# A change to a kernel

A Trainium2 kernel in Tile for eight cores. Each change is traced through the code before it is run; then its result is given, and at the end why.

## The inputs

From the reference program:

~~~python
D_MODEL = 1024
BATCH = 1
SEQ = 1024
DEPTH = 1
HEAD_DIM = 64
H_HGRN = 4
H_GLA = 6
H_RWKV = 6
W_HGRN = H_HGRN * HEAD_DIM
W_GLA = H_GLA * HEAD_DIM
W_RWKV = H_RWKV * HEAD_DIM
MIX_WIDTH = W_HGRN + W_GLA + W_RWKV
GLA_GATE_RANK = 16
GLA_GATE_NORMALIZER = 16.0
RWKV_DECAY_RANK = 64
RWKV_ICLR_RANK = 64
RWKV_GATE_RANK = 128
RWKV_GN_EPS = 64e-5
N_HGRN_COLS = 4 * W_HGRN
N_GLA_COLS = 4 * W_GLA + GLA_GATE_RANK
N_RWKV_COLS = 3 * W_RWKV + RWKV_DECAY_RANK + RWKV_ICLR_RANK + RWKV_GATE_RANK
N_IN = N_HGRN_COLS + N_GLA_COLS + N_RWKV_COLS
RWKV_SPLITS = [W_RWKV, 2 * W_RWKV, 3 * W_RWKV, 3 * W_RWKV + RWKV_DECAY_RANK,
               3 * W_RWKV + RWKV_DECAY_RANK + RWKV_ICLR_RANK]
D_FF = 4 * D_MODEL
CHUNK = 64
LN_EPS = 1e-5
RMS_EPS = 1e-5
F_MIN = 1e-30
DEEPNORM_ALPHA = (2.0 * DEPTH) ** 0.25
DEEPNORM_BETA = (8.0 * DEPTH) ** -0.25
kernel_name = "hybrid_hgrn2_gla_rwkv7_deepnorm_adaln"
_first_inputs = setup_float32
_narrow_inputs = setup_float32
~~~

The reference program's inputs, by name, type and shape, before any split over the cores:

~~~text
x: bfloat16 [1, 1024, 1024]
c: bfloat16 [1, 1024]
hgrn_lb_logits: bfloat16 [1, 256]
ada_w: bfloat16 [1, 1024, 6144]
ada_b: bfloat16 [1, 6144]
w_in: bfloat16 [1, 1024, 3984]
hgrn_norm_g: bfloat16 [1, 256]
gla_alpha_up: bfloat16 [1, 16, 384]
gla_alpha_b: bfloat16 [1, 384]
gla_norm_g: bfloat16 [1, 384]
rwkv_mu: bfloat16 [1, 1408]
rwkv_w0: bfloat16 [1, 384]
rwkv_w_up: bfloat16 [1, 64, 384]
rwkv_a0: bfloat16 [1, 384]
rwkv_a_up: bfloat16 [1, 64, 384]
rwkv_g_up: bfloat16 [1, 128, 384]
rwkv_k_k: bfloat16 [1, 384]
rwkv_k_a: bfloat16 [1, 384]
rwkv_r_k: bfloat16 [1, 6, 64]
rwkv_gn_g: bfloat16 [1, 384]
rwkv_gn_b: bfloat16 [1, 384]
w_out: bfloat16 [1, 1024, 1024]
ln1_g: bfloat16 [1, 1024]
ln1_b: bfloat16 [1, 1024]
mlp_w_up: bfloat16 [1, 1024, 4096]
mlp_w_down: bfloat16 [1, 4096, 1024]
ln2_g: bfloat16 [1, 1024]
ln2_b: bfloat16 [1, 1024]
~~~

## The kernel

This version passes the check below.

~~~python
import contextlib
import numpy as np
import ml_dtypes
import concourse.bass as bass
from concourse import mybir
from concourse.libnrt import PhysicalAddress, get_dma_mask_from_physical, logical_to_physical_core_id
from concourse.kernels.custom_comms.mesh import tile_mesh_allgather_device
F32 = mybir.dt.float32
BF = mybir.dt.bfloat16
A = mybir.AluOpType
AF = mybir.ActivationFunctionType
AX = mybir.AxisListType
G8 = [list(range(8))]
ALPHA = 2.0 ** 0.25
P = 128
def input_shard_spec():
    return {}
def _level_mask(h):
    s = np.arange(P)[:, None]
    t = np.arange(P)[None, :]
    return ((s // h) % 2 == 0) & ((t // h) % 2 == 1) & (s // (2 * h) == t // (2 * h))
def _diag_mask(g):
    s = np.arange(P)[:, None]
    t = np.arange(P)[None, :]
    return (s // g == t // g) & (s <= t)
def _consts():
    s = np.arange(P)[:, None]
    t = np.arange(P)[None, :]
    first = [np.eye(P), (s // 64 == t // 64)]
    rest = [s <= t, s < t]
    for l in range(7):
        m = _level_mask(1 << l).T.reshape(P, -1, 2, 1 << l)[:, :, 0, :].reshape(P, 64)
        rest.append(m)
    on = np.ones((64, 64))
    for g, ms in ((16, (_level_mask(32), _level_mask(16))), (64, ())):
        d = _diag_mask(g)[0:64, 0:64]
        rest += [np.concatenate([m[0:64, 0:64]] * 2, 0) for m in (_diag_mask(g),) + ms]
        rest.append(np.concatenate([on, d], 0))
    rest.append(np.eye(P) - (s // 64 == t // 64) / 64.0)
    f = np.concatenate([np.asarray(m, np.float32) for m in first], 1)
    r = np.concatenate([np.asarray(m, np.float32) for m in rest], 1)
    tbl = np.zeros((8, P, 10), np.float32)
    for pid in range(8):
        tbl[pid, :, 0:8] = (np.arange(8) < pid)[None, :]
        tbl[pid, :, 8] = float(pid > 0)
        if pid > 0:
            tbl[pid, pid - 1, 9] = 1.0
    return f.astype(ml_dtypes.bfloat16), r.astype(ml_dtypes.bfloat16), tbl
NSLOT = 9
MH = 2 * P + 7 * 64
MG = MH + 4 * 64
MC = MG + 2 * 64
NMK = MC + P
LNEXP = "natural_log_exp_and_others"
def kernel(tc, ins, outs):
    nc = tc.nc
    V, S, PE, PL = nc.vector, nc.scalar, nc.tensor, nc.gpsimd
    out = outs[0]
    cf, cr, tblnp = _consts()
    cf_d = nc.inline_tensor(cf, name="cfirst")
    cr_d = nc.inline_tensor(cr, name="crest")
    tbl_d = nc.inline_tensor(tblnp, name="ctbl")
    pid = nc.partition_id()
    st = contextlib.ExitStack()
    cp = st.enter_context(tc.sbuf_pool(name="cp", bufs=1))
    wp = st.enter_context(tc.sbuf_pool(name="wp", bufs=NSLOT))
    ps = st.enter_context(tc.psum_pool(name="ps", bufs=1))
    acc = st.enter_context(tc.psum_pool(name="acc", bufs=1))
    mixs = contextlib.ExitStack()
    mp = mixs.enter_context(tc.sbuf_pool(name="mp", bufs=1))
    def T(pool, shape, dt, name, tag=None, bufs=None):
        kw = {}
        if tag is not None:
            kw["tag"] = tag
        if bufs is not None:
            kw["bufs"] = bufs
        return pool.tile(shape, dt, name=name, **kw)
    def F3(name, shape=None, g=""):
        return T(mp, shape or [P, 3, P], F32, name, "f384" + g, 3)
    def B3(name, shape=None, g=""):
        return T(mp, shape or [P, 3, P], BF, name, "b384" + g, 2)
    def PS(shape, name, dt=F32, g=False):
        return ps.tile(shape, dt, name=name, tag="psg" if g else "psr", bufs=2 if g else 4)
    def after(later, *earlier):
        for e in earlier:
            tc.add_manual_dep(later.ins, e.ins.name, mybir.DependencyInfo(mybir.DependencyClass.NoSync, mybir.DependencyReason.SCHED_ONLY), reason="table order")
    fl = lambda t: t.rearrange("p a b -> p (a b)")
    def dep(later, earlier):
        tc.add_manual_dep(later.ins, earlier.ins.name, mybir.DependencyInfo(mybir.DependencyClass.Sync, mybir.DependencyReason.DATA), reason="dma order")
    def warm_pe(n, src, w=512):
        t = ps.tile([P, 512], F32, name="pwm", tag="psr", bufs=4)
        for _ in range(n):
            PE.matmul(t[:, 0:w], ident, src, start=True, stop=True)
    sync = nc.sync
    wdmas = []
    def wslot(name):
        return wp.tile([P, 4096], BF, name=name, tag="w")
    def wdma(o, i, after=None):
        d = sync.dma_start(out=o, in_=i)
        if len(wdmas) >= 2:
            dep(d, wdmas[-2])
        if after is not None:
            dep(d, after)
        wdmas.append(d)
        return d
    def load_cols(w, c0, n, name, after=None):
        t = wslot(name)
        v = t[:, 0:8 * n].rearrange("p (k n) -> p k n", k=8)
        wdma(v, w[:, c0:c0 + n].rearrange("(k p) n -> p k n", p=P), after)
        return v
    w_in = ins["w_in"][0]
    crow = T(mp, [8, P], BF, "crow")
    cst = T(cp, [P, 2 * P], BF, "cst")
    xt = T(cp, [P, 1024], BF, "xt")
    xlast = T(mp, [8, 1024], BF, "xlast")
    tbl = T(cp, [P, 10], F32, "tbl")
    prow = T(mp, [36, P], BF, "prow")
    prow2 = T(mp, [48, P], BF, "prow2")
    lw_ = T(mp, [65, 384], BF, "lw_")
    la_ = T(mp, [65, 384], BF, "la_")
    aup = T(mp, [17, 384], BF, "aup")
    gup = T(mp, [P, 384], BF, "gup")
    mk = T(mp, [P, NMK], BF, "mk")
    warm = T(cp, [P, 1], F32, "warm")
    lnb = T(cp, [P, 1], F32, "lnb")
    zr = T(cp, [1, 640], BF, "zr")
    V.memset(warm[:], 0.0)
    eps1 = T(cp, [P, 1], F32, "eps1")
    eps64 = T(cp, [P, 1], F32, "eps64")
    V.memset(eps1[:], 1e-5)
    V.memset(eps64[:], 64e-5)
    V.memset(lnb[:], float(10 * np.log(2.0)))
    V.memset(zr[:], 0.0)
    S.activation(warm[:], warm[:], AF.Tanh)
    sync.dma_start(out=crow[:], in_=ins["c"][0].rearrange("(b p) -> b p", p=P))
    sync.dma_start(out=cst[:], in_=cf_d[:])
    ada1 = wslot("ada1")[:, 0:2048].rearrange("p (k n) -> p k n", k=8)
    nc.scalar.dma_start(out=ada1, in_=ins["ada_w"][0, :, bass.ds(pid * 256, 256)].rearrange("(k p) n -> p k n", p=P))
    sync.dma_start(out=xt[:], in_=ins["x"][0, bass.ds(pid * P, P), :])
    RB = 2576
    sync.dma_start(out=prow2[:], in_=ins["ada_b"][0].rearrange("(b p) -> b p", p=P))
    sync.dma_start(out=xlast[:], in_=ins["x"][0].rearrange("(c q) d -> c q d", q=P)[:, P - 1, :])
    sync.dma_start(out=tbl[:], in_=tbl_d[bass.ds(pid, 1)].rearrange("a p c -> (a p) c"))
    w_hx = load_cols(w_in, RB + 1152, 256, "w_hx")
    rows = [("rwkv_mu", 0, 11), ("rwkv_k_k", 11, 3), ("rwkv_k_a", 14, 3), ("rwkv_r_k", 17, 3),
            ("ln1_g", 20, 8), ("ln1_b", 28, 8)]
    for nm, r0, n in rows:
        src = ins[nm][0]
        if nm == "rwkv_r_k":
            src = src.flatten()
        sync.dma_start(out=prow[r0:r0 + n, :], in_=src.rearrange("(b p) -> b p", p=P))
    ident = cst[:, 0:P]
    bones = cst[:, P:2 * P]
    Ut = T(mp, [P, 7, 6, P], BF, "Ut", "big")
    PL.memset(Ut[:, 0:4], 0.0)
    pc_ = PS([P, 8], "pc_", BF)
    PE.transpose(pc_[:], crow[:], ident[0:8, 0:8])
    cf32 = T(mp, [P, 8], F32, "cf32")
    V.tensor_copy(cf32[:], pc_[:])
    cth = T(mp, [P, 8], F32, "cth")
    S.activation(cth[:], cf32[:], AF.Tanh, scale=0.5)
    cact0 = T(mp, [P, 8], F32, "cact0")
    V.scalar_tensor_tensor(cact0[:], cth[:], 1.0, cf32[:], A.add, A.mult)
    cact = T(cp, [P, 8], BF, "cact")
    V.tensor_scalar(cact[:], cact0[:], 0.5, None, A.mult)
    pm1 = PS([P, 2], "pm1")
    for j in range(2):
        for k in range(8):
            PE.matmul(pm1[:, j:j + 1], ada1[:, k, j * P:(j + 1) * P], cact[:, k:k + 1], start=(k == 0), stop=(k == 7))
    m1 = T(cp, [P, 2], F32, "m1")
    m1c = V.tensor_copy(m1[:], pm1[:])
    m1all = T(cp, [P, 8, 2], F32, "m1all")
    tile_mesh_allgather_device(tc, m1all[:], m1[:], "R p f -> S p R f", replica_groups=G8)
    w_k = load_cols(w_in, RB + 384, 384, "w_k", m1c)
    sync.dma_start(out=lw_[0:64, :], in_=ins["rwkv_w_up"][0])
    sync.dma_start(out=lw_[64:65, :], in_=ins["rwkv_w0"][0:1, :])
    sync.dma_start(out=la_[0:64, :], in_=ins["rwkv_a_up"][0])
    sync.dma_start(out=la_[64:65, :], in_=ins["rwkv_a0"][0:1, :])
    w_r = load_cols(w_in, RB, 384, "w_r")
    w_v = load_cols(w_in, RB + 768, 384, "w_v")
    sync.dma_start(out=gup[:], in_=ins["rwkv_g_up"][0])
    sync.dma_start(out=aup[0:16, :], in_=ins["gla_alpha_up"][0])
    sync.dma_start(out=aup[16:17, :], in_=ins["gla_alpha_b"][0:1, :])
    wdma(mk[:], cr_d[:])
    w_gr = load_cols(w_in, 1024 + 1152, 400, "w_gr")
    w_hi = load_cols(w_in, 512, 512, "w_hi")
    w_hq = load_cols(w_in, 0, 512, "w_hq")
    bcp = T(cp, [P, 1408], BF, "bcp")
    boff = {}
    o0 = 0
    for nm in ("hgrn_norm_g", "gla_norm_g", "rwkv_gn_g", "rwkv_gn_b"):
        n = ins[nm].shape[-1]
        boff[nm] = bcp[:, o0:o0 + n]
        sync.dma_start(out=boff[nm], in_=ins[nm][0:1, :].to_broadcast([P, n]))
        o0 += n
    ada2 = wslot("ada2")[:].rearrange("p (k n) -> p k n", k=8)
    wdma(ada2, ins["ada_w"][0, :, bass.ds(pid * 512 + 2048, 512)].rearrange("(k p) n -> p k n", p=P))
    w_gk = load_cols(w_in, 1024 + 384, 384, "w_gk")
    w_gv = load_cols(w_in, 1024 + 768, 384, "w_gv")
    w_gq = load_cols(w_in, 1024, 384, "w_gq")
    wo = [load_cols(ins["w_out"][0], n * 512, 512, "w_o") for n in range(2)]
    PL.memset(Ut[:, 4:7], 0.0)
    Sb = T(mp, [P, 3, P], BF, "Sb")
    PL.memset(Sb[:], 0.0)
    Sw = T(mp, [P, 5, P], BF, "Sw")
    PL.memset(Sw[:], 0.0)
    rst = T(cp, [P, 3, P], F32, "rst")
    PL.memset(rst[:], 1.0)
    PL.memset(rst[:, :, 0:1], 0.0)
    th = T(mp, [65, P], BF, "th")
    PL.memset(th[64:65, :], 1.0)
    hax = T(mp, [65, P], BF, "hax")
    PL.memset(hax[64:65, :], 1.0)
    idc = T(mp, [P, 64], BF, "idc")
    PL.tensor_tensor(idc[:], ident[:, 0:64], ident[:, 64:128], A.add)
    X = T(mp, [P, 6, P], BF, "X")
    XT = T(mp, [P, 6, P], BF, "XT")
    idb = ident.unsqueeze(1).to_broadcast([P, 6, P])
    PL.tensor_copy(X[:], idb)
    PL.tensor_copy(XT[:], idb)
    pp2 = PS([P, 48], "pp2", BF)
    PE.transpose(pp2[:], prow2[:], ident[0:48, 0:48])
    adab = T(cp, [P, 48], F32, "adab")
    V.tensor_copy(adab[:], pp2[:])
    pp = PS([P, 36], "pp", BF)
    PE.transpose(pp[:], prow[:], ident[0:36, 0:36])
    prm = T(cp, [P, 36], F32, "prm")
    V.tensor_copy(prm[:], pp[:])
    mu = prm[:, 0:11]
    omu = T(cp, [P, 11], F32, "omu")
    V.tensor_scalar(omu[:], mu, -1.0, 1.0, A.mult, A.add)
    omka = T(cp, [P, 3], F32, "omka")
    V.tensor_scalar(omka[:], prm[:, 14:17], -1.0, 1.0, A.mult, A.add)
    px = [PS([P, 4, P], "px", BF), PS([P, 4, P], "px", BF)]
    for k in range(8):
        PE.transpose(px[k % 2][:, k // 2, :], xt[:, k * P:(k + 1) * P], ident)
    sel = T(mp, [8, 1], BF, "sel")
    V.tensor_copy(sel[:], tbl[0:8, 9:10])
    ph = PS([P, 8], "ph")
    for k in range(8):
        PE.matmul(ph[:, k:k + 1], xlast[:, k * P:(k + 1) * P], sel[:], start=True, stop=True)
    warm_pe(8, Ut[:, 0, 0:4, :])
    mod = T(cp, [P, 48], F32, "mod")
    V.tensor_tensor(mod[:, 0:16], m1all[:].rearrange("p a b -> p (a b)"), adab[:, 0:16], A.add)
    s1p = T(cp, [P, 8], F32, "s1p")
    V.tensor_scalar(s1p[:], mod[:, 8:16], 1.0, None, A.add)
    sh1 = mod[:, 0:8]
    hT2 = [T(mp, [P, 4, 129], BF, "hT%d" % i) for i in range(2)]
    hT = lambda k: hT2[k % 2][:, k // 2, :]
    hp = T(mp, [P, 8], F32, "hp")
    V.tensor_tensor(hp[:], ph[:], s1p[:], A.mult)
    V.tensor_tensor(hp[:], hp[:], sh1, A.add)
    for i in range(2):
        V.tensor_scalar(hT2[i][:, :, 0], hp[:, i:8:2], tbl[:, 8:9], None, A.mult)
    for k in range(8):
        o_, i_ = hT(k)[:, 1:129], px[k % 2][:, k // 2, :]
        if k % 2:
            S.activation(o_, i_, AF.Identity, scale=s1p[:, k:k + 1], bias=sh1[:, k:k + 1])
        else:
            V.tensor_scalar(o_, i_, s1p[:, k:k + 1], sh1[:, k:k + 1], A.mult, A.add)
    def zero_bank(dst):
        n = dst.shape[-1]
        PE.matmul(dst, zr[:, 512:640], zr[:, 0:n], start=True, stop=False, skip_group_check=True)
    oa = [acc.tile([P, 512], F32, name="oa%d" % i) for i in range(2)]
    zero_bank(oa[0][:])
    zero_bank(oa[1][:])
    def oacc(head, lhsT, rhs, w=64):
        c0 = head * 64
        b, o = divmod(c0, 512)
        assert o + w <= 512
        PE.matmul(oa[b][:, o:o + w], lhsT, rhs, start=False, stop=False, skip_group_check=True)
    def zfm(w, c0, n, name, halo):
        nb = n // P
        q = 129 if halo else P
        t = PS([P, 3 if halo else 4, q], name, g=not halo)
        for b in range(nb):
            for k in range(8):
                PE.matmul(t[:, b, :], w[:, k, c0 + b * P:c0 + (b + 1) * P], hT(k)[:, 129 - q:129], start=(k == 0), stop=(k == 7))
        return t
    def ztm(w, c0, n, name):
        t = PS([P, 512], name, g=True)
        for k in range(8):
            PE.matmul(t[:, 0:n], hT(k)[:, 1:129], w[:, k, c0:c0 + n], start=(k == 0), stop=(k == 7))
        return t
    sh = {}
    def shift_mix(z, nb, r0, name, tag):
        t1 = T(mp, [P, 3, P], F32, name + "_t", "smt", 2)
        o = T(mp, [P, nb, P], BF, name, tag)
        for b in range(nb):
            S.activation(t1[:, b, :], z[:, b, 1:129], AF.Copy, scale=omu[:, r0 + b:r0 + b + 1])
        for b in range(nb):
            V.scalar_tensor_tensor(o[:, b, :], z[:, b, 0:128], mu[:, r0 + b:r0 + b + 1], t1[:, b, :], A.mult, A.add)
        return o
    def rwkv():
        zx = zfm(w_hx, 0, 256, "zx", True)
        hx = shift_mix(zx, 2, 9, "hx", "hx")
        S.activation(th[0:64, :], hx[0:64, 0, :], AF.Tanh)
        V.tensor_copy(hax[0:64, :], hx[64:128, 0, :])
        sg = F3("sg", [P, P])
        pw = PS([P, 3, P], "pw")
        pa = PS([P, 3, P], "pa")
        zk = zfm(w_k, 0, 384, "zk", True)
        for b in range(3):
            PE.matmul(pw[:, b, :], lw_[:, b * P:(b + 1) * P], th[:], start=True, stop=True)
        for b in range(3):
            PE.matmul(pa[:, b, :], la_[:, b * P:(b + 1) * P], hax[:], start=True, stop=True)
        zrr = zfm(w_r, 0, 384, "zrr", True)
        km = shift_mix(zk, 3, 3, "km", "A1")
        kkr = T(mp, [P, 3, P], BF, "kkr", "A2")
        ksq = B3("ksq")
        rm = shift_mix(zrr, 3, 0, "rm", "rm")
        zv = zfm(w_v, 0, 384, "zv", True)
        for b in range(3):
            V.tensor_scalar(kkr[:, b, :], km[:, b, :], prm[:, 11 + b:12 + b], None, A.mult)
        V.tensor_tensor(ksq[:], kkr[:], kkr[:], A.mult)
        pss = PS([P, 3, P], "pss")
        PE.matmul(pss[:], bones, ksq[:], start=True, stop=True)
        tw = F3("tw")
        ta = B3("ta")
        t1_ = S.activation(tw[:], pw[:], AF.Tanh, scale=0.5)
        t2_ = S.activation(sg[:], hx[:, 1, :], AF.Tanh, scale=0.5)
        t3_ = S.activation(ta[:], pa[:], AF.Tanh, scale=0.5)
        pl1 = S.preload_act_table_set(LNEXP)
        after(pl1, t1_, t2_, t3_)
        vm = shift_mix(zv, 3, 6, "vm", "vm")
        sgb = T(mp, [P, P], BF, "sgb")
        PL.tensor_scalar(sgb[:], sg[:], 0.5, 0.5, A.mult, A.add)
        DC = 0.5 * float(np.exp(-0.5))
        lw = F3("lw")
        V.tensor_scalar(lw[:], tw[:], 1.0, -DC, A.add, A.mult)
        kss = F3("kss")
        V.tensor_scalar(kss[:], pss[:], 1e-24, None, A.max)
        bb = T(mp, [P, 3, P], F32, "bb", "B1")
        V.tensor_tensor_scan(fl(bb[:]), fl(rst[:]), fl(lw[:]), 0.0, A.mult, A.add)
        krs = B3("krs")
        ln1_ = S.activation(kss[:], kss[:], AF.Ln, scale=float(2 ** 20))
        after(ln1_, pl1)
        sh["pl1"], sh["ln1"] = pl1, S.activation(krs[:], kss[:], AF.Exp, scale=-0.5, bias=lnb[:])
        dd = T(mp, [P, 3, P], F32, "dd", "B2")
        V.tensor_tensor(dd[:], bb[:], bb[:, :, 63:64].to_broadcast([P, 3, P]), A.subtract)
        ai = T(mp, [P, 3, P], BF, "ai", "A9")
        V.tensor_scalar(ai[:], ta[:], 0.5, 0.5, A.mult, A.add)
        E1x = T(mp, [P, 3, 130], BF, "E1x", "A6")
        E1 = E1x[:, :, 2:130]
        E1p = E1x[:, :, 1:129]
        E2 = T(mp, [P, 3, P], BF, "E2", "A5")
        S.activation(E1, dd[:], AF.Exp)
        S.activation(E1x[:, :, 1], bb[:, :, 63], AF.Exp, scale=-1.0)
        S.activation(E2[:], dd[:], AF.Exp, scale=-1.0)
        kk = T(mp, [P, 3, P], BF, "kk", "A3")
        V.tensor_tensor(kk[:], kkr[:], krs[:], A.mult)
        AR = T(mp, [P, 3, 2, P], BF, "AR")
        Bh = T(mp, [P, 3, P], BF, "Bh", "A7")
        Kh = T(mp, [P, 3, P], BF, "Kh", "A8")
        kn = T(mp, [P, 3, P], BF, "kn")
        for b in range(3):
            V.tensor_scalar(kn[:, b, :], ai[:, b, :], prm[:, 14 + b:15 + b], omka[:, b:b + 1], A.mult, A.add)
        V.tensor_tensor(Bh[:], kk[:], ai[:], A.mult)
        V.tensor_tensor(kn[:], kn[:], km[:], A.mult)
        V.scalar_tensor_tensor(AR[:, :, 0, :], kk[:], -1.0, E1p, A.mult, A.mult)
        V.tensor_tensor(Bh[:], Bh[:], E2[:], A.mult)
        V.tensor_tensor(AR[:, :, 1, :], rm[:], E1, A.mult)
        V.tensor_tensor(Kh[:], kn[:], E2[:], A.mult)
        Gm = T(mp, [P, 6, 512], BF, "Gm")
        for h in range(6):
            b, r = h // 2, 64 * (h % 2)
            pg = PS([P, 512], "pg")
            rhs = AR[r:r + 64, b, :, :].rearrange("p a b -> p (a b)")
            PE.matmul(pg[:, 0:256], Bh[r:r + 64, b, :], rhs, start=True, stop=True)
            PE.matmul(pg[:, 256:512], Kh[r:r + 64, b, :], rhs, start=True, stop=True)
            S.copy(Gm[:, h, :].rearrange("p (a b) -> p a b", b=P)[:, 0:4:3, :], pg[:].rearrange("p (a b) -> p a b", b=P)[:, 0:4:3, :])
            V.tensor_tensor(Gm[:, h, 128:384], pg[:, 128:384], mk[:, 0:256], A.mult)
            PL.tensor_tensor(Gm[:, h, 384:512], Gm[:, h, 384:512], mk[:, 0:P], A.mult)
        yield
        D1 = T(mp, [P, 3], F32, "D1")
        D2 = T(mp, [P, 3], F32, "D2")
        Pd = T(mp, [P, 3], F32, "Pd")
        S.activation(D2[:], dd[:, :, 127], AF.Exp)
        S.activation(D1[:], bb[:, :, 63], AF.Exp)
        S.activation(Pd[:], bb[:, :, 127], AF.Exp)
        ARs = T(mp, [P, 3, 2, P], BF, "ARs")
        for b in range(3):
            S.activation(ARs[:, b], AR[:, b], AF.Copy, scale=D1[:, b:b + 1])
        BKe = T(mp, [P, 2, 3, P], BF, "BKe")
        for b in range(3):
            PL.tensor_scalar(BKe[:, 0, b, :], Bh[:, b, :], D2[:, b:b + 1], None, A.mult)
            bke = PL.tensor_scalar(BKe[:, 1, b, :], Kh[:, b, :], D2[:, b:b + 1], None, A.mult)
        tb = T(mp, [P, 3, P], BF, "tb")
        after(PL.tensor_tensor(tb[:], rm[:], kn[:], A.mult), bke)
        for b in range(3):
            PL.tensor_scalar(tb[:, b, :], tb[:, b, :], prm[:, 17 + b:18 + b], None, A.mult)
        dP = T(mp, [P, 3, 64], F32, "dP")
        for b in range(3):
            PL.tensor_scalar(dP[:, b, :], idc[:], Pd[:, b:b + 1], None, A.mult)
        ZA = T(mp, [P, 6, P], BF, "ZA")
        vt = T(mp, [P, 6, 64], BF, "vt")
        BKt = T(mp, [P, 2, 384], BF, "BKt")
        def half(t, l, odd):
            return t.rearrange("p a (c two w) -> p a c two w", two=2, w=1 << l)[:, :, :, odd, :]
        def tm_copies():
            pt1 = PS([P, 3, P], "pt1", BF)
            pvc = PS([P, 3, P], "pvc")
            for b in range(3):
                PE.transpose(pt1[:, b, :], ARs[:, b, 0, :], ident)
                PE.matmul(pvc[:, b, :], vm[:, b, :], mk[:, MC:MC + P], start=True, stop=True)
            S.copy(ZA[:, :, 64:128], pt1[:].rearrange("p a (h k) -> p (a h) k", h=2))
            S.copy(vt[:].rearrange("p h k -> p (h k)"), fl(pvc[:]))
        def tm_copies2():
            pt2 = PS([P, 6, P], "pt2", BF)
            for b in range(3):
                PE.transpose(pt2[:, b, :], BKe[:, 0, b, :], ident)
                PE.transpose(pt2[:, 3 + b, :], BKe[:, 1, b, :], ident)
            S.copy(BKt[:].rearrange("p a b -> p (a b)"), fl(pt2[:]))
            pz = PS([P, 6, 64], "pz")
            for h in range(6):
                PE.matmul(pz[:, h, :], Gm[:, h, 256:384], vt[:, h, :], start=True, stop=True)
            S.copy(ZA[:, :, 0:64], pz[:])
        for l in range(0, 7):
            h = 1 << l
            cw = lambda t: t.rearrange("p a (c w) -> p a c w", w=h)
            m = mk[:, 2 * P + 64 * l:2 * P + 64 * l + 64].unsqueeze(1).to_broadcast([P, 3, 64])
            for g in range(2):
                hs = slice(3 * g, 3 * g + 3)
                pu = PS([P, 3, 64], "pu")
                for j in range(3):
                    PE.matmul(pu[:, j, :], Gm[:, 3 * g + j, 0:128], half(X[:, hs], l, 0)[:, j], start=True, stop=True)
                ue = half(Ut[:, l, hs, :], l, 0)
                V.tensor_tensor(ue, cw(pu[:]), cw(m), A.mult)
                if l < 6:
                    pxx = PS([P, 3, 64], "pxx")
                    for j in range(3):
                        PE.matmul(pxx[:, j, :], ident, half(X[:, hs], l, 0)[:, j], start=True, stop=False)
                        PE.matmul(pxx[:, j, :], XT[:, 3 * g + j, :], ue[:, j], start=False, stop=True)
                pxt = PS([P, 3, 64], "pxt")
                for j in range(3):
                    PE.matmul(pxt[:, j, :], Ut[:, l, 3 * g + j, :], half(XT[:, hs], l, 1)[:, j], start=True, stop=True)
                if l < 6:
                    S.copy(half(X[:, hs], l, 0), cw(pxx[:]))
                xo = half(XT[:, hs], l, 1)
                V.tensor_tensor(xo, xo, cw(pxt[:]), A.add)
                yield
            if l == 2:
                tm_copies()
            if l == 4:
                tm_copies2()
        SA0 = T(mp, [P, 6, 64], BF, "SA0")
        Wt = T(mp, [P, 6, 64], BF, "Wt")
        for g in range(2):
            psw = PS([P, 3, P], "psw")
            for j in range(3):
                PE.matmul(psw[:, j, :], XT[:, 3 * g + j, :], ZA[:, 3 * g + j, :], start=True, stop=True)
            V.tensor_copy(Wt[:, 3 * g:3 * g + 3, :], psw[:, :, 64:128])
            S.copy(SA0[:, 3 * g:3 * g + 3, :], psw[:, :, 0:64])
        XR = T(mp, [P, 3, 2, 64], BF, "XR")
        pmm = PS([P, 3, P], "pmm")
        for b in range(3):
            PE.matmul(pmm[:, b, :], Wt[:, 2 * b:2 * b + 2, :].rearrange("p h k -> p (h k)"), BKt[:, 0, b * P:(b + 1) * P], start=True, stop=True)
        puu = PS([P, 3, P], "puu")
        for b in range(3):
            vp = vt[:, 2 * b:2 * b + 2, :].rearrange("p h k -> p (h k)")
            sp = SA0[:, 2 * b:2 * b + 2, :].rearrange("p h k -> p (h k)")
            PE.matmul(puu[:, b, :], BKt[:, 1, b * P:(b + 1) * P], vp, start=True, stop=False)
            PE.matmul(puu[:, b, :], BKt[:, 0, b * P:(b + 1) * P], sp, start=False, stop=True)
        for r in (0, 64):
            V.tensor_tensor(XR[r:r + 64, :, 0, :], pmm[r:r + 64, :, r:r + 64], dP[r:r + 64], A.add)
        for r in (0, 64):
            S.copy(XR[r:r + 64, :, 1, :], puu[r:r + 64, :, r:r + 64])
        XRall = T(mp, [P, 8, 384], BF, "XRall")
        tile_mesh_allgather_device(tc, XRall[:], XR[:].rearrange("p a c b -> p (a c b)"), "R p f -> S p R f", replica_groups=G8, stream="r")
        yield
        pq = PS([P, 3, P], "pq")
        PE.matmul(pq[:], ident, ARs[:, :, 1, :], start=True, stop=False, skip_group_check=True)
        for h in range(6):
            b, r = h // 2, 64 * (h % 2)
            PE.matmul(pq[r:r + 64, b, :], Wt[:, h, :], Gm[:, h, 128:256], start=False, stop=False, skip_group_check=True)
        Qt = T(mp, [P, 3, P], BF, "Qt")
        S.copy(Qt[:], pq[:])
        sh["Qt"] = Qt
        for h in range(6):
            oacc(10 + h, Gm[:, h, 384:512], vt[:, h, :])
            oacc(10 + h, Gm[:, h, 128:256], SA0[:, h, :])
        def bonus():
            pbn = PS([P, 6], "pbn")
            for b in range(3):
                PE.matmul(pbn[:, 2 * b:2 * b + 2], tb[:, b, :], bones[:, 0:P:64], start=True, stop=True)
            bon = T(mp, [P, 6], F32, "bon")
            V.tensor_copy(bon[:], pbn[:])
            pgt = PS([P, 384], "pgt")
            PE.matmul(pgt[:], sgb[:], gup[:], start=True, stop=True)
            gtt = B3("gtt", [P, 384])
            S.copy(gtt[:], pgt[:])
            gadd = T(mp, [P, 384], BF, "gadd")
            pbv = PS([P, 3, P], "pbv", BF)
            for b in range(3):
                PE.transpose(pbv[:, b, :], vm[:, b, :], ident)
            yield
            V.tensor_tensor(gadd[:].rearrange("p (h k) -> p h k", h=6), pbv[:].rearrange("p a (h k) -> p (a h) k", h=2), bon[:].unsqueeze(2).to_broadcast([P, 6, 64]), A.mult)
            yield
            V.tensor_tensor(gadd[:], gadd[:], boff["rwkv_gn_b"], A.add)
            yield
            V.tensor_tensor(gadd[:], gadd[:], gtt[:], A.mult)
            V.tensor_tensor(gmr[:, 640:1024], boff["rwkv_gn_g"], gtt[:], A.mult)
            sh["gadd"] = gadd
        sh["bonus"] = bonus()
        yield
        xr = XRall[:].rearrange("p c (a t b) -> p c a t b", a=3, t=2)
        sh["gate"] = S.copy(Sall[:, 1], xr[:, 0, :, 1, :])
        for c in range(1, 7):
            for r in (0, 64):
                psn = PS([P, 3, 64], "psn")
                PE.matmul(psn[r:r + 64], ident[r:r + 64, r:r + 64], xr[r:r + 64, c, :, 1, :], start=True, stop=False, skip_group_check=True)
                for b in range(3):
                    PE.matmul(psn[r:r + 64, b, :], xr[r:r + 64, c, b, 0, :], Sall[r:r + 64, c, b, :], start=False, stop=False, skip_group_check=True)
                S.copy(Sall[r:r + 64, c + 1], psn[r:r + 64])
            warm_pe(sh["fill"], xt[:, 0:P], P)
            yield
    def rwkv_fin():
        for r in (0, 64):
            (V.tensor_copy if r == 0 else S.copy)(Sb[r:r + 64, :, r:r + 64], Sall[r:r + 64, bass.ds(pid, 1), :, :].rearrange("p o a b -> p (o a) b"))
        for b in range(3):
            oacc(10 + 2 * b, sh["Qt"][:, b, :], Sb[:, b, :], w=P)
    rst8 = T(cp, [P, 5, 8], F32, "rst8")
    PL.memset(rst8[:], 1.0)
    PL.memset(rst8[:, :, 0:1], 0.0)
    Sall = T(mp, [P, 8, 3, 64], BF, "Sall")
    PL.memset(Sall[:, 0], 0.0)
    XG = T(mp, [P, 330], BF, "XG")
    bend = T(mp, [P, 5], F32, "bend")
    gmr = T(mp, [P, 1024], BF, "gmr")
    qins = {}
    def logsig(src, n, name):
        au = F3(name + "_a", [P, n, P], "g")
        S.activation(au[:], src, AF.Abs)
        S.activation(au[:], au[:], AF.Exp, scale=-1.0)
        after(S.activation(au[:], au[:], AF.Ln, bias=1.0), sh["pl3"])
        V.scalar_tensor_tensor(fl(au[:]), fl(src), 0.0, fl(au[:]), A.min, A.subtract)
        return au
    def gla(name, n, q, k, lg, ls, vtok, head0, pair0, levels, g, m0):
        A_ = lambda i: ("A%d" % i) if name == "g" else None
        nl = len(levels)
        b = T(mp, [P, n, P], F32, name + "_b", "B1" if name == "g" else "B2")
        V.tensor_tensor_scan(fl(b[:]), fl(rst[:, 0:n, :]), fl(lg[:]), 0.0, A.mult, A.add)
        V.tensor_scalar(bend[:, pair0:pair0 + n], b[:, :, 127], ls, None, A.mult)
        Ei = T(mp, [P, n, 2, P], BF, name + "_Ei")
        for p_ in range(n):
            S.activation(Ei[:, p_, 1, :], b[:, p_, :], AF.Exp, scale=-ls, bias=bend[:, pair0 + p_:pair0 + p_ + 1])
        ke = T(mp, [P, n, P], BF, name + "_ke", A_(4))
        V.tensor_tensor(ke[:], k[:], Ei[:, :, 1, :], A.mult)
        yield
        pk = PS([P, n, P], name + "_pk", BF, g=True)
        for p_ in range(n):
            PE.transpose(pk[:, p_, :], ke[:, p_, :], ident)
        kt = T(mp, [P, n, P], BF, name + "_kt", A_(6))
        S.copy(kt[:], pk[:])
        pu = PS([P, n, P], name + "_pu", g=True)
        for p_ in range(n):
            PE.matmul(pu[:, p_, :], kt[:, p_, :], vtok[:, p_ * P:(p_ + 1) * P], start=True, stop=True)
        xg = XG[:, 0:320].rearrange("p (a v) -> p a v", a=5)
        S.copy(xg[0:64, pair0:pair0 + n, :], pu[0:64, :, 0:64])
        V.tensor_copy(xg[64:128, pair0:pair0 + n, :], pu[64:128, :, 64:128])
        yield
        D = T(mp, [P, nl + 1, n, P], F32, name + "_D", "gD")
        bv = b[:].rearrange("p a (c w) -> p (a c) w", w=g)
        PL.tensor_tensor(D[:, 0].rearrange("p a (c w) -> p (a c) w", w=g), bv, bv[:, :, g // 2 - 1:g // 2].to_broadcast([P, n * P // g, g]), A.subtract)
        V.tensor_scalar(D[:, 0], D[:, 0], 43.0 / ls, -43.0 / ls, A.min, A.max)
        for li, h in enumerate(levels, 1):
            bv = b[:].rearrange("p a (c w) -> p (a c) w", w=2 * h)
            dv = D[:, li].rearrange("p a (c w) -> p (a c) w", w=2 * h)
            rf = bv[:, :, h - 1:h].to_broadcast([P, n * 64 // h, h])
            V.tensor_tensor(dv[:, :, h:2 * h], bv[:, :, h:2 * h], rf, A.subtract)
            PL.tensor_tensor(dv[:, :, 0:h], rf, bv[:, :, 0:h], A.subtract)
        E = T(mp, [P, nl + 2, n, P], BF, name + "_E", "gE")
        S.activation(E[:, 0:nl + 1], D[:], AF.Exp, scale=ls)
        S.activation(E[:, nl + 1], D[:, 0], AF.Exp, scale=-ls)
        yield
        S.activation(Ei[:, :, 0, :], b[:], AF.Exp, scale=ls)
        qin = T(mp, [P, n, P], BF, name + "_qin", A_(5))
        PL.tensor_tensor(qin[:], q[:], Ei[:, :, 0, :], A.mult)
        qins[name] = qin
        qh = T(mp, [P, nl + 1, n, P], BF, name + "_qh")
        kh = T(mp, [P, nl + 1, n, P], BF, name + "_kh")
        f4 = lambda t: t.rearrange("p a b c -> p a (b c)")
        V.tensor_tensor(f4(qh[:]), f4(E[:, 0:nl + 1]), fl(q[:]).unsqueeze(1).to_broadcast([P, nl + 1, n * P]), A.mult)
        PL.tensor_tensor(f4(kh[:]), f4(E[:, 1:nl + 2]), fl(k[:]).unsqueeze(1).to_broadcast([P, nl + 1, n * P]), A.mult)
        yield
        inner = [(0, nl)] + [(li, li - 1) for li in range(2, nl + 1)]
        ni = len(inner)
        sm = T(mp, [P, n, 2, ni + 1, 64], BF, name + "_sm")
        mv = mk[:, m0:m0 + (ni + 1) * 64].rearrange("p (i t) -> p i t", i=ni + 1)
        for p_ in range(n):
            for r in range(2):
                pc = PS([P, ni + 1, 64], name + "_pc", g=True)
                kr, qr = kh[64 * r:64 * r + 64, :, p_, :], qh[64 * r:64 * r + 64, :, p_, :]
                for i, (qi, ki) in enumerate(inner):
                    for t0 in (0, 64):
                        PE.matmul(pc[t0:t0 + 64, i, :], kr[:, ki, t0:t0 + 64], qr[:, qi, t0:t0 + 64], start=True, stop=True)
                PE.matmul(pc[0:64, ni, :], kr[:, 0, 0:64], qr[:, 1, 64:128], start=True, stop=True)
                PE.matmul(pc[64:128, ni, :], kr[:, nl, 64:128], qr[:, 0, 64:128], start=True, stop=True)
                V.tensor_tensor(sm[:, p_, r], pc[:], mv, A.mult)
            yield
            if p_ > 0:
                av(p_ - 1, sm, ni, head0, vtok)
        av(n - 1, sm, ni, head0, vtok)
        yield
    def av(p_, sm, ni, head0, vtok):
        def part(s0, s1, t0, i):
            PE.matmul(oa[b][t0:t0 + 64, o:o + 64], sm[s0:s1, p_, r, i, :], vtok[s0:s1, hd * 64:hd * 64 + 64], start=False, stop=False, skip_group_check=True)
        for r in range(2):
            hd = 2 * p_ + r
            b, o = divmod((head0 + hd) * 64, 512)
            for i in range(ni):
                part(0, 64, 0, i)
                if i:
                    part(64, 128, 64, i)
            part(0, 128, 64, ni)
    def silu_gate(t, z, n, normg, dst, name):
        t2 = B3(name + "_t2", [P, n], g="g")
        V.scalar_tensor_tensor(t2[:], t, 1.0, z, A.add, A.mult)
        PL.tensor_scalar(dst, t2[:], 0.5, None, A.mult)
        PL.tensor_tensor(dst, dst, normg, A.mult)
    def glah():
        zg_r = ztm(w_gr, 0, 384, "zg_r")
        pha = PS([16, P], "pha", g=True)
        for k in range(8):
            PE.matmul(pha[:], w_gr[:, k, 384:400], hT(k)[:, 1:129], start=(k == 0), stop=(k == 7))
        hal = T(mp, [17, P], BF, "hal")
        V.memset(hal[:], 1.0)
        S.copy(hal[0:16, :], pha[:])
        yield
        zh_i = ztm(w_hi, 0, 512, "zh_i")
        hv = T(mp, [P, 256], BF, "hv", "A9")
        S.copy(hv[:], zh_i[:, 0:256])
        yield
        pl2 = S.preload_act_table_set("exp_and_others")
        after(pl2, sh["ln1"])
        sgl_t = F3("sgl_t", [P, 384], g="g")
        t1_ = S.activation(sgl_t[:], zg_r[:, 0:384], AF.Tanh, scale=0.5)
        shg_t = F3("shg_t", [P, 256], g="g")
        t2_ = S.activation(shg_t[:], zh_i[:, 256:512], AF.Tanh, scale=0.5)
        silu_gate(sgl_t[:], zg_r[:, 0:384], 384, boff["gla_norm_g"], gmr[:, 256:640], "sgl")
        silu_gate(shg_t[:], zh_i[:, 256:512], 256, boff["hgrn_norm_g"], gmr[:, 0:256], "shg")
        zh_q = zfm(w_hq, 0, 512, "zh_q", False)
        tq = F3("tq", [P, 2, P], g="g")
        t3_ = S.activation(tq[:], zh_q[:, 0:2, :], AF.Tanh, scale=0.5)
        pl3 = S.preload_act_table_set(LNEXP)
        for t_ in (t1_, t2_, t3_):
            after(t_, pl2)
            after(pl3, t_)
        sh["pl3"] = pl3
        yield
        hq = T(mp, [P, 2, P], BF, "hq", "A7")
        hq0 = B3("hq0", [P, 2, P], g="g")
        V.scalar_tensor_tensor(fl(hq0[:]), fl(tq[:]), 1.0, fl(zh_q[:, 0:2, :]), A.add, A.mult)
        PL.tensor_scalar(hq[:], hq0[:], 0.5 * 0.125, None, A.mult)
        hlog = logsig(zh_q[:, 2:4, :], 2, "hl")
        hkx = F3("hkx", [P, 2, P], g="g")
        V.tensor_tensor(hkx[:], hlog[:], zh_q[:, 2:4, :], A.subtract)
        hk = T(mp, [P, 2, P], BF, "hk", "A8")
        S.activation(hk[:], hkx[:], AF.Exp)
        V.tensor_scalar(hlog[:], hlog[:], float(np.log(1e-30)), None, A.max)
        yield
        pal = PS([P, 3, P], "pal", g=True)
        for b in range(3):
            PE.matmul(pal[:, b, :], aup[:, b * P:(b + 1) * P], hal[:], start=True, stop=True)
        glog = logsig(pal[:], 3, "gl")
        yield
        zg_k = zfm(w_gk, 0, 384, "zg_k", False)
        gk = T(mp, [P, 3, P], BF, "gk", "A1")
        S.copy(gk[:], zg_k[:, 0:3, :])
        yield
        zg_v = ztm(w_gv, 0, 384, "zg_v")
        gv = T(mp, [P, 384], BF, "gv", "A3")
        S.copy(gv[:], zg_v[:, 0:384])
        yield
        gq = T(mp, [P, 3, P], BF, "gq", "A2")
        gh = gla("h", 2, hq, hk, hlog, 1.0, hv, 0, 3, [64, 32, 16], 16, MH)
        gg = gla("g", 3, gq, gk, glog, 1.0 / 16.0, gv, 4, 0, [64], 64, MG)
        for g_ in (gh, gg, gh, gg):
            next(g_)
            yield
        V.tensor_copy(XG[:, 320:325], bend[:])
        V.tensor_tensor(XG[:, 325:330], bend[:], XG[:, 320:325], A.subtract)
        XGall = T(mp, [P, 8, 330], BF, "XGall")
        tile_mesh_allgather_device(tc, XGall[:], XG[:], "R p f -> S p R f", replica_groups=G8, stream="g")
        sh["XGall"] = XGall
        yield "sent"
        zg_q = zfm(w_gq, 0, 384, "zg_q", False)
        S.mul(gq[:], zg_q[:, 0:3, :], 0.125)
        yield
        for g_ in (gh, gg, gh, gg):
            next(g_)
            yield
        sh["gh"], sh["gg"] = gh, gg
    def coefs():
        XGall = sh["XGall"]
        cm = tbl[:, 0:8]
        lp = T(mp, [P, 5, 8], F32, "lp")
        V.tensor_tensor(lp[:], XGall[:, :, 320:325].rearrange("p c a -> p a c"), XGall[:, :, 325:330].rearrange("p c a -> p a c"), A.add)
        V.tensor_tensor(lp[:], lp[:], cm.unsqueeze(1).to_broadcast([P, 5, 8]), A.mult)
        yield
        ic = T(mp, [P, 5, 8], F32, "ic")
        V.tensor_tensor_scan(fl(ic[:]), fl(rst8[:]), fl(lp[:]), 0.0, A.mult, A.add)
        yield
        V.tensor_tensor(ic[:], ic[:, :, 7:8].to_broadcast([P, 5, 8]), ic[:], A.subtract)
        S.activation(ic[:], ic[:], AF.Exp)
        yield
        cf_ = T(mp, [P, 5, 8], F32, "cf_")
        V.tensor_tensor(cf_[:], ic[:], cm.unsqueeze(1).to_broadcast([P, 5, 8]), A.mult)
        Wc = T(mp, [P, 5, 7, 64], BF, "Wc", "big")
        for p_ in range(5):
            eng = V if p_ in (0, 1, 2) else PL
            eng.tensor_tensor(Wc[:, p_], XGall[:, 0:7, p_ * 64:p_ * 64 + 64], cf_[:, p_, 0:7].unsqueeze(2).to_broadcast([P, 7, 64]), A.mult)
        yield
        pws = PS([P, 5, 64], "pws")
        for c in range(7):
            PE.matmul(pws[:], ident, Wc[:, :, c, :], start=(c == 0), stop=(c == 6))
            if c == 2:
                yield
        yield
        V.tensor_copy(Sw[0:64, :, 0:64], pws[0:64])
        V.tensor_copy(Sw[64:128, :, 64:128], pws[64:128])
        for p_ in range(5):
            src = qins["g"][:, p_, :] if p_ < 3 else qins["h"][:, p_ - 3, :]
            oacc(4 + 2 * p_ if p_ < 3 else 2 * (p_ - 3), src, Sw[:, p_, :], w=P)
    def modrest():
        pm2 = PS([P, 4], "pm2", g=True)
        for j in range(4):
            for k in range(8):
                PE.matmul(pm2[:, j:j + 1], ada2[:, k, j * P:(j + 1) * P], cact[:, k:k + 1], start=(k == 0), stop=(k == 7))
        m2 = T(cp, [P, 4], F32, "m2")
        V.tensor_copy(m2[:], pm2[:])
        m2all = T(cp, [P, 8, 4], F32, "m2all")
        tile_mesh_allgather_device(tc, m2all[:], m2[:], "R p f -> S p R f", replica_groups=G8, stream="m2")
        yield
        PL.tensor_tensor(mod[:, 16:48], m2all[:].rearrange("p a b -> p (a b)"), adab[:, 16:48], A.add)
        PL.tensor_scalar(s2p[:], mod[:, 32:40], 1.0, None, A.add)
        PL.tensor_tensor(hsc[:], prm[:, 20:28], s2p[:], A.mult)
        PL.tensor_tensor(hbi[:], prm[:, 28:36], s2p[:], A.mult)
        PL.tensor_tensor(hbi[:], hbi[:], mod[:, 24:32], A.add)
        PL.tensor_scalar(g1p[:, 0:8], mod[:, 16:24], 1.0, None, A.add)
        PL.tensor_scalar(g1p[:, 8:16], mod[:, 40:48], 1.0, None, A.add)
        yield
        gate_bcast(0, gbc1)
        yield
    def fold(pieces, eng=None):
        for i in pieces:
            k, n = divmod(i, 2)
            (eng or V).tensor_tensor(wo[n][:, k, :], wo[n][:, k, :], gbc1[:, n * 512:(n + 1) * 512], A.mult)
    s2p = T(cp, [P, 8], F32, "s2p")
    hsc = T(cp, [P, 8], F32, "hsc")
    hbi = T(cp, [P, 8], F32, "hbi")
    g1p = T(cp, [P, 16], BF, "g1p")
    gbc1 = T(cp, [P, 1024], BF, "gbc1")
    def gate_bcast(i, dst):
        for hf in range(2):
            pgb = PS([P, 4, P], "pgb")
            for j in range(4):
                c_ = i * 8 + hf * 4 + j
                PE.matmul(pgb[:, j, :], g1p[:, c_:c_ + 1].to_broadcast([P, P]), ident, start=True, stop=True)
            S.copy(dst[:, hf * 512:(hf + 1) * 512], fl(pgb[:]))
    R, G, M2 = rwkv(), glah(), modrest()
    def step(g, n=1):
        for _ in range(n):
            if next(g, "end") == "end":
                return
    step(R, 16)
    step(G, 5)
    step(M2, 1)
    step(G, 7)
    step(R)
    step(G, 100)
    oT = T(cp, [P, 8, P], BF, "oT")
    og = T(mp, [P, 1024], BF, "og", "xlast")
    osq = T(mp, [P, 16, 64], BF, "osq")
    ssm = T(mp, [P, 16], F32, "ssm")
    var = T(mp, [P, 16], F32, "var")
    rs = T(mp, [P, 16], F32, "rs")
    on = T(mp, [P, 16, 64], BF, "on", "h_qh")
    onf = on[:].rearrange("p h k -> p (h k)")
    hd = lambda t: t.rearrange("p (h k) -> p h k", k=64)
    oA, oB, oR = hd(oa[0][:]), hd(oa[1][:, 0:128]), hd(oa[1][:, 128:512])
    aI = T(mp, [P, 2, P], BF, "aI")
    AH = 1.1875
    PL.tensor_scalar(aI[:, 0, :], ident, AH, None, A.mult)
    PL.tensor_scalar(aI[:, 1, :], ident, ALPHA - AH, None, A.mult)
    def out_part(k0, k1, last=False):
        poT = PS([P, k1 - k0, P], "poT", BF)
        for k in range(k0, k1):
            PE.transpose(poT[:, k - k0, :], og[:, k * P:(k + 1) * P], ident)
        V.tensor_copy(oT[:, k0:k1], poT[:])
        for n in range(2):
            for k in range(k0, k1):
                PE.matmul(po[n][:], oT[:, k, :], wo[n][:, k, :], start=False, stop=last and k == k1 - 1, skip_group_check=True)
    po = []
    def po_init():
        po.extend(PS([P, 512], "po", g=True) for n in range(2))
        for n in range(2):
            for i in range(2):
                PE.matmul(po[n][:], aI[:, i, :], xt[:, n * 512:(n + 1) * 512], start=(i == 0), stop=False, skip_group_check=True)
            yield
    def norms(parts, eps_):
        h0, h1 = parts[0][0], parts[-1][1]
        for a, b, src in parts:
            S.activation(osq[:, a:b], src, AF.Square)
        yield
        V.tensor_reduce(ssm[:, h0:h1], osq[:, h0:h1], AX.X, A.add)
        yield
        after(S.activation(var[:, h0:h1], ssm[:, h0:h1], AF.Ln, scale=1.0 / 64, bias=eps_[:]), sh["pl3"])
        S.activation(rs[:, h0:h1], var[:, h0:h1], AF.Exp, scale=-0.5)
        yield
        for a, b, src in parts:
            V.tensor_tensor(on[:, a:b], src, rs[:, a:b].unsqueeze(2).to_broadcast([P, b - a, 64]), A.mult)
        if h0 == 0:
            V.tensor_tensor(og[:, 0:640], onf[:, 0:640], gmr[:, 0:640], A.mult)
        else:
            V.tensor_tensor(onf[:, 640:1024], onf[:, 640:1024], gmr[:, 640:1024], A.mult)
            V.tensor_tensor(og[:, 640:1024], onf[:, 640:1024], sh["gadd"][:], A.add)
        yield
    ET = mybir.EngineType
    C, PI, NG, NR, BN = coefs(), po_init(), norms(((0, 8, oA), (8, 10, oB)), eps1), norms(((10, 16, oR),), eps64), sh["bonus"]
    step(sh["gh"], 4)
    step(M2, 1)
    with tc.manual_schedule(engines={ET.PE, ET.DVE, ET.Activation, ET.Pool}):
        sh["fill"] = 4
        step(C, 4)
        step(M2, 1)
        fold((0, 1), PL)
        step(C)
        fold(range(2, 10), PL)
        step(sh["gg"], 2)
        step(C)
        step(sh["gg"])
        step(C)
        step(C)
        step(sh["gg"])
        step(R)
        step(PI)
        step(R)
        step(NG)
        step(BN)
        step(R)
        step(NG)
        step(PI)
        step(BN, 3)
        step(R)
        step(NG)
        step(R)
        step(NG)
        fold((10, 11))
        step(R)
        fold((12,))
        rwkv_fin()
        step(NR)
        out_part(0, 5)
        step(NR, 2)
        fold((13, 14, 15))
        step(NR, 1)
        out_part(5, 8, True)
        warm_pe(12, xt[:, 0:512])
    wu = []
    for n in range(8):
        wu.append(load_cols(ins["mlp_w_up"][0], n * 512, 512, "w_u", sh["gate"] if n == 1 else None))
    mixs.close()
    fp = st.enter_context(tc.sbuf_pool(name="fp", bufs=1, reuse_waits="tile"))
    wp2 = st.enter_context(tc.sbuf_pool(name="wp2", bufs=8, reuse_waits="tile"))
    wd = []
    for hf in range(2):
        for n in range(4):
            t = wp2.tile([P, 4096], BF, name="w_d", tag="w2")
            v = t[:].rearrange("p (k n) -> p k n", k=8)
            wdma(v, ins["mlp_w_down"][0, n * 1024:(n + 1) * 1024, hf * 512:(hf + 1) * 512].rearrange("(k p) n -> p k n", p=P))
            wd.append(v)
    lnp = T(fp, [P, 4, 1024], BF, "lnp")
    for i, nm in enumerate(("ln1_g", "ln1_b", "ln2_g", "ln2_b")):
        nc.scalar.dma_start(out=lnp[:, i, :], in_=ins[nm][0:1, :].to_broadcast([P, 1024]))
    def ln_scale(stt, name):
        ag = T(fp, [P, 2], F32, name + "_ag")
        V.bn_aggr(ag[:], stt.rearrange("p a b -> p (a b)"))
        r = T(fp, [P, 3], F32, name + "_r")
        after(S.activation(r[:, 0:1], ag[:, 1:2], AF.Ln, bias=eps1[:]), sh["pl3"])
        S.activation(r[:, 1:2], r[:, 0:1], AF.Exp, scale=-0.5)
        V.scalar_tensor_tensor(r[:, 2:3], ag[:, 0:1], -1.0, r[:, 1:2], A.mult, A.mult)
        return ag[:, 0:1], r[:, 1:2], r[:, 2:3]
    st1 = T(fp, [P, 2, 6], F32, "st1")
    for n in range(2):
        V.bn_stats(st1[:, n, :], po[n][:])
    mu1, rs1, nb1 = ln_scale(st1[:], "l1")
    n1 = [T(fp, [P, 512], BF, "n1%d" % n) for n in range(2)]
    V.tensor_scalar(n1[0][:], po[0][:], mu1, rs1, A.subtract, A.mult)
    S.activation(n1[1][:], po[1][:], AF.Identity, scale=rs1, bias=nb1)
    h2 = [T(fp, [P, 4, P], BF, "h2%d" % n) for n in range(2)]
    for n in range(2):
        pxx1 = PS([P, 4, P], "pxx1", BF)
        for k in range(4):
            PE.transpose(pxx1[:, k, :], n1[n][:, k * P:(k + 1) * P], ident)
        for k in range(4):
            c = 4 * n + k
            if n:
                S.activation(h2[n][:, k, :], pxx1[:, k, :], AF.Identity, scale=hsc[:, c:c + 1], bias=hbi[:, c:c + 1])
            else:
                V.tensor_scalar(h2[n][:, k, :], pxx1[:, k, :], hsc[:, c:c + 1], hbi[:, c:c + 1], A.mult, A.add)
    aT = T(fp, [P, 32, P], BF, "aT")
    x1 = T(fp, [P, 1024], F32, "x1")
    gbc2 = T(fp, [P, 1024], BF, "gbc2")
    oall = [T(fp, [P, 8, 512], BF, "oall%d" % i) for i in range(2)]
    for i in range(2):
        PL.memset(fl(oall[i][:]), 0.0)
    for n in range(8):
        pu = PS([P, 4, P], "pup")
        for j in range(4):
            for k in range(8):
                PE.matmul(pu[:, j, :], wu[n][:, k, j * P:(j + 1) * P], h2[k // 4][:, k % 4, :], start=(k == 0), stop=(k == 7))
        rl = T(fp, [P, 4, P], BF, "rl", "rl", 2)
        S.activation(rl[:], pu[:], AF.Relu)
        V.tensor_tensor(aT[:, 4 * n:4 * n + 4, :], rl[:], rl[:], A.mult)
        if n == 2:
            for i in range(2):
                PL.tensor_tensor(x1[:, i * 512:(i + 1) * 512], n1[i][:], lnp[:, 0, i * 512:(i + 1) * 512], A.mult)
            PL.tensor_tensor(x1[:], x1[:], lnp[:, 1, :], A.add)
        if n == 4:
            gate_bcast(1, gbc2)
    t2 = T(fp, [P, 1024], F32, "t2")
    st2 = T(fp, [P, 4, 6], F32, "st2")
    for i, (c0, w) in enumerate(((0, 512), (512, 256), (768, 256))):
        pd = acc.tile([P, 512], F32, name="pd", tag="oa%d" % (i % 2))
        for f in range(32):
            PE.matmul(pd[:, 0:w], aT[:, f, :], wd[4 * (c0 // 512) + f // 8][:, f % 8, c0 % 512:c0 % 512 + w], start=(f == 0), stop=(f == 31))
        sl = slice(c0, c0 + w)
        V.tensor_tensor(t2[:, sl], pd[:, 0:w], gbc2[:, sl], A.mult)
        V.scalar_tensor_tensor(t2[:, sl], x1[:, sl], ALPHA, t2[:, sl], A.mult, A.add)
        for q in range(c0, c0 + w, 256):
            V.bn_stats(st2[:, q // 256, :], t2[:, q:q + 256])
    mu2, rs2, nb2 = ln_scale(st2[:], "l2")
    n2 = T(fp, [P, 1024], BF, "n2")
    V.tensor_scalar(n2[:, 0:512], t2[:, 0:512], mu2, rs2, A.subtract, A.mult)
    S.activation(n2[:, 512:1024], t2[:, 512:1024], AF.Identity, scale=rs2, bias=nb2)
    x2 = [T(fp, [P, 512], BF, "x2%d" % i) for i in range(2)]
    for hf in range(2):
        sl = slice(hf * 512, (hf + 1) * 512)
        i_ = V.tensor_tensor(x2[hf][:], n2[:, sl], lnp[:, 2, sl], A.mult)
        if hf:
            after(i_, last)
        last = V.tensor_tensor(x2[hf][:], x2[hf][:], lnp[:, 3, sl], A.add)
    for hf in range(2):
        nc.sync.dma_start(out=out[0, 0:P, hf * 512:(hf + 1) * 512], in_=x2[hf][:])
    phys = lambda l, arm: logical_to_physical_core_id(l, arm.node_id_4, trn_type="TRN2")
    with tc.collective(replica_groups=G8, shared_outs=[o[:] for o in oall], sems=2, stream="o") as cc:
        for arm in tc.SwitchCoreId([mybir.EngineType.Pool]):
            rank = arm.logical % 8
            dst = phys(arm.logical - rank, arm)
            pa = PhysicalAddress.from_phys(dst, node_id=arm.node_id_4)
            for hf in range(2):
                if rank:
                    cc.remote_dma(oall[hf][:, rank], x2[hf][:], remote_sem=cc.sems[hf], pid=pa.pnc, routing_id=pa.rid,
                                  dma_engine_mask=get_dma_mask_from_physical(phys(arm.logical, arm), dst))
                else:
                    n = sum(get_dma_mask_from_physical(phys(arm.logical + r, arm), dst).bit_count() for r in range(1, 8))
                    if hf == 0:
                        cc.wait_entry_barrier(synchronizes=[o[:] for o in oall])
                    cc.wait_inc(cc.sems[hf], n, acquire=[oall[hf][:]])
    for hf in range(2):
        sl = slice(hf * 512, (hf + 1) * 512)
        nc.sync.dma_start(out=out[0, P:, sl].rearrange("(r p) d -> p r d", p=P), in_=oall[hf][:, 1:8])
    st.close()
~~~

## The check

Each version is built for the chip and then run in the instruction-level simulator with its race detector on. The run must end, and the outputs must be finite and agree with the reference within bounds. A version can fail by a data race, a semaphore race, a deadlock, NaN or inf, wrong values, a read of memory that it has not written, or a refusal by the build. The simulator fills memory that was never written with NaN and refuses most reads of bytes that still belong to an earlier tile. Tile gives a tile its slot at its first write; tiles of one tag take their slots in the order in which the code first writes them, while other ready work may be reordered; a deadlock over slots is found when the kernel is built.

## Change 1, to the kernel above

~~~diff
--- before.py
+++ after.py
@@ -801,7 +801,10 @@
     def norms(parts, eps_):
         h0, h1 = parts[0][0], parts[-1][1]
         for a, b, src in parts:
-            S.activation(osq[:, a:b], src, AF.Square)
+            if h0 == 0:
+                V.tensor_tensor(osq[:, a:b], src, src, A.mult)
+            else:
+                S.activation(osq[:, a:b], src, AF.Square)
         yield
         V.tensor_reduce(ssm[:, h0:h1], osq[:, h0:h1], AX.X, A.add)
         yield
@@ -820,40 +823,39 @@
     C, PI, NG, NR, BN = coefs(), po_init(), norms(((0, 8, oA), (8, 10, oB)), eps1), norms(((10, 16, oR),), eps64), sh["bonus"]
     step(sh["gh"], 4)
     step(M2, 1)
+    step(BN, 4)
     with tc.manual_schedule(engines={ET.PE, ET.DVE, ET.Activation, ET.Pool}):
-        sh["fill"] = 4
+        sh["fill"] = 5
         step(C, 4)
+        warm_pe(3, xt[:, 0:512])
         step(M2, 1)
         fold((0, 1), PL)
         step(C)
         fold(range(2, 10), PL)
-        step(sh["gg"], 2)
+        step(R)
+        step(sh["gg"])
+        step(R)
+        step(sh["gg"])
+        sh["fill"] = 1
         step(C)
-        step(sh["gg"])
-        step(C)
+        step(R)
         step(C)
         step(sh["gg"])
         step(R)
+        step(sh["gg"])
+        step(C)
+        step(R)
+        step(NG, 2)
         step(PI)
         step(R)
+        step(PI)
+        rwkv_fin()
         step(NG)
-        step(BN)
-        step(R)
+        step(NR, 1)
         step(NG)
-        step(PI)
-        step(BN, 3)
-        step(R)
-        step(NG)
-        step(R)
-        step(NG)
-        fold((10, 11))
-        step(R)
-        fold((12,))
-        rwkv_fin()
-        step(NR)
+        step(NR, 2)
+        fold(range(10, 16))
         out_part(0, 5)
-        step(NR, 2)
-        fold((13, 14, 15))
         step(NR, 1)
         out_part(5, 8, True)
         warm_pe(12, xt[:, 0:512])
~~~

### Trace

1. The diff, hunk by hunk.
 - `norms`, `h0 == 0` arm: the square moves from `S.activation(osq[:, a:b], src, AF.Square)` to `V.tensor_tensor(osq[:, a:b], src, src, A.mult)`. It touches `osq`, `oa[0]` and `oa[1]`.
 - `step(BN, 4)` moves ahead of the manual schedule. It touches psr tiles `pbn`, `pgt`, `pbv`, the tag `b384`, and `gadd`, `gmr`.
 - `sh["fill"]` is 5, later 1. A new `warm_pe(3, xt[:, 0:512])` uses tag psr.
 - R, gg, C, NG, NR and PI are interleaved anew. `rwkv_fin()` moves between NG steps 2 and 3. The folds 10 to 15 are gathered before `out_part(0, 5)`.

2. The new square: where do its operands live? NG is built as `norms(((0, 8, oA), (8, 10, oB)), eps1)`. `oA = hd(oa[0][:])` and `oB = hd(oa[1][:, 0:128])`. `oa` comes from `acc`, which is `tc.psum_pool(name="acc", bufs=1)`. So `src` is PSUM for both parts: [128, 8, 64] fp32 over a full 2 KiB bank, then [128, 2, 64]. The call passes `src` as in0 and again as in1, so both tensor inputs are PSUM. The old activation had one PSUM input.

3. Is that operand pair legal? The Trainium skill's page on PSUM says that a VectorE instruction may take at most one tensor input from PSUM, and that given two, the second is read as zeros with no error from the chip. Its exceptions are pointer scalars and two match-instruction pairs; `tensor_tensor` is not among them, and naming the same address twice is still two tensor inputs.

4. Does passing code contain such a pair? `shift_mix` has `z` in PSUM with `t1` in SBUF. `hkx` has `hlog` in SBUF with `zh_q` in PSUM. `logsig` has `src` in PSUM with `au` in SBUF. `gadd` has `pbv` in PSUM with `bon` in SBUF. The norm multiply has `src` with `rs` in SBUF. Every one has a single PSUM tensor, so no printed line shows the builder accepting two.

5. What follows if the build lets it through? Modelled as hardware, `osq[:, 0:10]` is x·0 = 0 and `ssm` is 0. Then `var = Ln(1e-5)` and `rs = exp(5.76)`, about 316, in place of 1/rms. The HGRN and GLA heads enter `og` with the wrong scale, and `out_part(0, 5)` carries that into `po`. The values stay finite and are far off. Only a builder and simulator that both ignore the rule would give correct squares.

6. Are the R steps enough? Before the block R takes 16 + 1 steps: one yield after `Gm`, 14 in the level loop, one after the gather, one after `sh["bonus"]`, which makes 17. The state loop `range(1, 7)` has 6 yields. The new block has `step(R)` six times, the sixth between the two `step(PI)` calls. `rwkv_fin()` follows it, so `Sall[:, 7]` is written before the `bass.ds(pid, 1)` read.

7. C: `step(C, 4)` reaches the yield after `Wc`. The fifth runs `c` 0 to 2, the sixth runs 3 to 6, the seventh does `Sw` and `oacc`, and the eighth is empty. All eight are still there. `qins` was filled in the fourth segment of each `gla`, run inside `step(G, 100)`.

8. gg has n = 3: yields 5, 6 and 7 for the pairs, and 8 after `av(1)` and `av(2)`. The new order has four gg steps, all before `step(NG, 2)`. The seventh C step is also before it. So `oA` and `oB` are complete when squared.

9. Slots of psr, four in all. `pws` is first written in the fifth C step and read in the seventh. R trips 1, 2 and 3 now fall between, each with two `psn` and one `pwm`. With `pws` holding one slot, three remain, and each `psn` is freed by its own `S.copy`. Does a later tile have to wait for the slot of `pws`? In a strict ring the fourth allocation after it would, and the copy that frees `pws` would stand later in the fixed order. Tile allocates from a free pool, so any released slot serves, and trip 2 takes trip 1's slots.

10. psg has two slots. `po` takes both at the first PI step, after the fourth gg step, so the last `pc` has already been consumed by the `sm` multiply. PI's second step precedes both `out_part` calls, so both `po` banks are initialised.

11. `rwkv_fin` writes `oa[1]` columns 128 to 511 between NG's squares and NG's multiply of `oB`. The bytes are disjoint but the bank is shared. The matmuls have `start=False`, so they clear no bits, and Tile serializes two engines on a bank of one tensor. NR's first step reads `oR` after it.

12. BN moved early: `gmr` exists, `vm`, `tb` and `sgb` were written in R, and four steps cover its three yields and its end. `sh["gadd"]` is set before NR's last step. `gmr[:, 640:1024]` is disjoint from the gate columns 0 to 639 and is read only in NR's fourth step.

13. NG has 2 + 1 + 1 steps and NR has 1 + 2 + 1, so each reaches its multiply. `og[:, 0:640]` is written before `out_part(0, 5)`. Folds 10 to 15 cover `wo` k = 5 to 7, used only by `out_part(5, 8, True)`; k = 0 to 4 were folded by `range(2, 10)` and `(0, 1)`. `gbc1` comes from the M2 step ahead of the first fold. `warm_pe` at width 512 fits one bank.

14. Weighing: the reordering holds on every count. The square with two PSUM inputs breaks an operand rule on every schedule. A build-time operand check meets it first; if the build is silent, wrong values follow as in step 5. No printed line shows which check exists. The forecast is a refusal by the build, with wrong values as the second possibility.

Verdict before the run: the build refuses it (chance of passing: 14 in 100).

### Result

The version was refused by the build.

~~~text
AssertionError: tensor_tensor: in0 and in1 cannot both be in PSUM; an instruction reads at most one non-scalar input from PSUM (copy one to SBUF first)
~~~

## Trying a fix

Steps 2 and 3 found this: the message's in0 and in1 are both `src` in the new `V.tensor_tensor`, against a limit of one non-scalar PSUM input. A repair that keeps the square on VectorE needs an SBUF operand; `osq` can hold the copy. Step 4 found no other such pair.

~~~diff
--- before.py
+++ after.py
@@ -803,5 +803,6 @@
         for a, b, src in parts:
             if h0 == 0:
-                V.tensor_tensor(osq[:, a:b], src, src, A.mult)
+                V.tensor_copy(osq[:, a:b], src)
+                V.tensor_tensor(osq[:, a:b], osq[:, a:b], osq[:, a:b], A.mult)
             else:
                 S.activation(osq[:, a:b], src, AF.Square)
~~~

The copy has one PSUM input and the square none, so the refusal goes. No tile is added. Rounding to bf16 before squaring adds a small relative error that a mean over 64 values dampens. Both new operations precede `rwkv_fin()` in the fixed order. The remaining risk is a fault the refusal hid, chiefly `pws` holding a psr slot across three R trips; free-slot allocation makes a deadlock there unlikely. Chance of passing: 87 in 100.

The patched version passed the check.

The pass confirms that the operand pair was the refusal's cause, and that the reordered schedule builds and runs in the simulator; the patched version was not run on a chip. The patch cures the fault and keeps all of change 1. It gives up squaring from fp32 `src`, since the squares now start from bf16 values, and adds one VectorE copy per part.

## Why change 1 failed

The rule that decides the case is given by the message and by the Trainium skill's page on PSUM: a VectorE instruction takes at most one tensor input from PSUM, and naming one address twice makes no difference. Before the change these lines were safe because `S.activation(osq[:, a:b], src, AF.Square)` has `src` as its single tensor input and squares it on ScalarE.

On a chip. The build refuses this version, so no program exists and nothing reaches a chip.

The trace in hindsight. The forecast was right, by the real cause: steps 2 and 3 decided it.

Step 10 is false in "`po` takes both at the first PI step". `po_init` writes `po[0]` and then yields; a slot is taken at first write, so `po[1]` takes its slot at the second PI step. The other counts hold: six R steps, eight C, four gg, four NG, four NR.

Step 14 left open whether the builder checks the rule, and offered wrong values second; the message settles the first. The patched version keeps the reordering of steps 6 to 13, and it passed in the simulator; step 5's figures were not run.

To carry over. When a VectorE instruction such as `tensor_tensor` has two tensor inputs, look up the memory of both: at most one may be in PSUM, and passing one PSUM tensor twice counts as two.
